# Nine cross-engine semaphores of the norm, attention and feed-forward handshakes start at one, with their waits moved up to match

A Trainium2 kernel in raw Bass, reviewed for correctness before it was run.

## The reference

~~~python
import jax, jax.numpy as jnp
from jax import lax
import numpy as np
D_MODEL = 2048
BATCH = 1
SEQ = 256
DEPTH = 2
CHUNK = 64
Q_BLOCK = 128
SB_HEADS = 8
SB_HEAD_DIM = 128
SB_WIDTH = SB_HEADS * SB_HEAD_DIM
MLA_HEADS = 8
MLA_NOPE = 128
MLA_ROPE = 64
MLA_V = 128
MLA_Q_LORA = 768
MLA_KV_LORA = 512
ROPE_THETA = 10000.0
D_FF = 5632
CONV_WIDTH = 3
EPS = 1e-6
IN_SPLITS = [SB_WIDTH, SB_WIDTH, SB_WIDTH, MLA_Q_LORA, MLA_KV_LORA, MLA_ROPE, D_MODEL, D_MODEL]
IN_COLS = int(sum(IN_SPLITS))
kernel_name = "hybrid_stickbreak_mla_convffn"
def rms_norm(x, g):
    xf = x.astype(jnp.float32)
    y = xf * lax.rsqrt(jnp.mean(xf * xf, axis=-1, keepdims=True) + EPS)
    return (y * g.astype(jnp.float32)).astype(x.dtype)
def rope_tables(seq, dim, dtype):
    inv = 1.0 / (ROPE_THETA ** (jnp.arange(0, dim, 2, dtype=jnp.float32) / dim))
    ang = jnp.arange(seq, dtype=jnp.float32)[:, None] * inv[None, :]
    return jnp.cos(ang).astype(dtype), jnp.sin(ang).astype(dtype)
def apply_rope(x, cos, sin):
    x1, x2 = jnp.split(x, 2, axis=-1)
    return jnp.concatenate([x1 * cos - x2 * sin, x1 * sin + x2 * cos], axis=-1)
def to_heads(t, n_heads):
    b, s, _ = t.shape
    return t.reshape(b, s, n_heads, -1).transpose(0, 2, 1, 3)
def from_heads(t):
    b, h, s, d = t.shape
    return t.transpose(0, 2, 1, 3).reshape(b, s, h * d)
def stick_breaking_attention(q, k, v):
    s_len = q.shape[2]
    scale = q.shape[-1] ** -0.5
    outs = []
    for blk in range(s_len // Q_BLOCK):
        q0 = blk * Q_BLOCK
        end = q0 + Q_BLOCK
        z = jnp.einsum('bhqd,bhkd->bhqk', q[:, :, q0:end], k[:, :, :end]).astype(jnp.float32) * scale
        qpos = q0 + jnp.arange(Q_BLOCK)[:, None]
        kpos = jnp.arange(end)[None, :]
        mask = kpos < qpos
        log_fail = jnp.where(mask, jax.nn.log_sigmoid(-z), 0.0)
        suffix = lax.cumsum(log_fail, axis=3, reverse=True) - log_fail
        a = jnp.where(mask, jnp.exp(jax.nn.log_sigmoid(z) + suffix), 0.0)
        outs.append(jnp.einsum('bhqk,bhkd->bhqd', a.astype(v.dtype), v[:, :, :end]))
    return jnp.concatenate(outs, axis=2)
def latent_attention(q_nope, q_rope, k_nope, k_rope, v):
    s_len = q_nope.shape[2]
    scale = (MLA_NOPE + MLA_ROPE) ** -0.5
    outs = []
    for blk in range(s_len // Q_BLOCK):
        q0 = blk * Q_BLOCK
        end = q0 + Q_BLOCK
        s_nope = jnp.einsum('bhqd,bhkd->bhqk', q_nope[:, :, q0:end], k_nope[:, :, :end])
        s_rope = jnp.einsum('bhqd,bkd->bhqk', q_rope[:, :, q0:end], k_rope[:, :end])
        s = (s_nope.astype(jnp.float32) + s_rope.astype(jnp.float32)) * scale
        qchunk = (q0 + jnp.arange(Q_BLOCK))[:, None] // CHUNK
        kchunk = jnp.arange(end)[None, :] // CHUNK
        s = jnp.where(kchunk <= qchunk, s, -jnp.inf)
        p = jax.nn.softmax(s, axis=-1)
        outs.append(jnp.einsum('bhqk,bhkd->bhqd', p.astype(v.dtype), v[:, :, :end]))
    return jnp.concatenate(outs, axis=2)
def causal_depthwise_conv(u, w, b):
    s_len = u.shape[1]
    up = jnp.pad(u, ((0, 0), (CONV_WIDTH - 1, 0), (0, 0)))
    acc = b + w[0] * up[:, 0:s_len]
    for i in range(1, CONV_WIDTH):
        acc = acc + w[i] * up[:, i:i + s_len]
    return acc
def hybrid_layer(x, cos, sin, norm1_g, w_in, b_gate, q_norm_g, w_uq, kv_norm_g, w_ukv,
                 w_proj_sb, w_proj_mla, w_out, norm2_g, w_up, conv_w, conv_b, w_down):
    b, s, _ = x.shape
    h = rms_norm(x, norm1_g)
    proj = h @ w_in
    cuts = [int(c) for c in np.cumsum(IN_SPLITS)[:-1]]
    sb_q, sb_k, sb_v, c_q, c_kv, k_rope, g_sb, g_mla = jnp.split(proj, cuts, axis=-1)
    o_sb = stick_breaking_attention(to_heads(sb_q, SB_HEADS), to_heads(sb_k, SB_HEADS),
                                    to_heads(sb_v, SB_HEADS))
    o_sb = from_heads(o_sb)
    q = to_heads(rms_norm(c_q, q_norm_g) @ w_uq, MLA_HEADS)
    q_nope, q_rope = q[..., :MLA_NOPE], apply_rope(q[..., MLA_NOPE:], cos, sin)
    kv = to_heads(rms_norm(c_kv, kv_norm_g) @ w_ukv, MLA_HEADS)
    k_nope, v = kv[..., :MLA_NOPE], kv[..., MLA_NOPE:]
    k_rope = apply_rope(k_rope, cos, sin)
    o_mla = from_heads(latent_attention(q_nope, q_rope, k_nope, k_rope, v))
    gate_sb = jax.nn.sigmoid(g_sb + b_gate[:D_MODEL])
    gate_mla = jax.nn.sigmoid(g_mla + b_gate[D_MODEL:])
    mixed = gate_sb * (o_sb @ w_proj_sb) + gate_mla * (o_mla @ w_proj_mla)
    x = x + mixed @ w_out
    h = rms_norm(x, norm2_g)
    u = causal_depthwise_conv(h @ w_up, conv_w, conv_b)
    gate, val = jnp.split(u, 2, axis=-1)
    x = x + (jax.nn.silu(gate) * val) @ w_down
    return x
def setup_inputs(seed: int = 0) -> dict:
    key = jax.random.key(seed)
    ks = jax.random.split(key, 20)
    f32 = jnp.float32
    def w(k, shape, fan_in):
        return jax.random.normal(k, shape, f32) * (fan_in ** -0.5)
    def gain(k, shape):
        return 1.0 + 0.02 * jax.random.normal(k, shape, f32)
    return {
        "x": jax.random.normal(ks[0], (BATCH, SEQ, D_MODEL), f32),
        "norm1_g": gain(ks[1], (DEPTH, D_MODEL)),
        "w_in": w(ks[2], (DEPTH, D_MODEL, IN_COLS), D_MODEL),
        "b_gate": 0.02 * jax.random.normal(ks[3], (DEPTH, 2 * D_MODEL), f32),
        "q_norm_g": gain(ks[4], (DEPTH, MLA_Q_LORA)),
        "w_uq": w(ks[5], (DEPTH, MLA_Q_LORA, MLA_HEADS * (MLA_NOPE + MLA_ROPE)), MLA_Q_LORA),
        "kv_norm_g": gain(ks[6], (DEPTH, MLA_KV_LORA)),
        "w_ukv": w(ks[7], (DEPTH, MLA_KV_LORA, MLA_HEADS * (MLA_NOPE + MLA_V)), MLA_KV_LORA),
        "w_proj_sb": w(ks[8], (DEPTH, SB_WIDTH, D_MODEL), SB_WIDTH),
        "w_proj_mla": w(ks[9], (DEPTH, MLA_HEADS * MLA_V, D_MODEL), MLA_HEADS * MLA_V),
        "w_out": w(ks[10], (DEPTH, D_MODEL, D_MODEL), D_MODEL),
        "norm2_g": gain(ks[11], (DEPTH, D_MODEL)),
        "w_up": w(ks[12], (DEPTH, D_MODEL, 2 * D_FF), D_MODEL),
        "conv_w": w(ks[13], (DEPTH, CONV_WIDTH, 2 * D_FF), CONV_WIDTH),
        "conv_b": 0.02 * jax.random.normal(ks[14], (DEPTH, 2 * D_FF), f32),
        "w_down": w(ks[15], (DEPTH, D_FF, D_MODEL), D_FF),
        "final_g": gain(ks[16], (D_MODEL,)),
    }
def reference(x, norm1_g, w_in, b_gate, q_norm_g, w_uq, kv_norm_g, w_ukv, w_proj_sb,
              w_proj_mla, w_out, norm2_g, w_up, conv_w, conv_b, w_down, final_g):
    cos, sin = rope_tables(x.shape[1], MLA_ROPE, x.dtype)
    for l in range(DEPTH):
        x = hybrid_layer(x, cos, sin, norm1_g[l], w_in[l], b_gate[l], q_norm_g[l], w_uq[l],
                         kv_norm_g[l], w_ukv[l], w_proj_sb[l], w_proj_mla[l], w_out[l],
                         norm2_g[l], w_up[l], conv_w[l], conv_b[l], w_down[l])
    return rms_norm(x, final_g)
_drawn_inputs = setup_inputs
def setup_inputs(seed=0):
    import zlib
    import numpy as np
    out = dict(_drawn_inputs(seed))
    spreads = {}
    factors = {'norm1_g': 4.087,
     'b_gate': 8.0,
     'q_norm_g': 8.0,
     'kv_norm_g': 8.0,
     'norm2_g': 2.808,
     'conv_b': 2.821,
     'final_g': 2.899}
    for name, (base, spread) in spreads.items():
        noise = np.random.default_rng([zlib.crc32(name.encode()), seed]).standard_normal(out[name].shape)
        drawn = base * np.exp(spread * noise) if base else spread * noise
        out[name] = __import__('jax').numpy.asarray(drawn.astype(out[name].dtype))
    for name, factor in factors.items():
        out[name] = (out[name] * factor).astype(out[name].dtype)
    return out
~~~

## The kernel before

This version passed the check below.

Parts that the change does not touch are left out, as marked.

~~~python
from contextlib import ExitStack, contextmanager
import numpy as np
import concourse.bass as bass
from concourse import mybir
F32 = mybir.dt.float32
F32R = mybir.dt.float32r
ALU = mybir.AluOpType
ACT = mybir.ActivationFunctionType
AX = mybir.AxisListType
P = 128
L = 2
D = 2048
S = 256
DT = D // P
HEADS = 8
ROPE = 64
CQ, CKV = 768, 512
CQT, CKVT = CQ // P, CKV // P
FF = 5632
EPS = 1e-6
SB_SCALE = float(P) ** -0.5
MLA_SCALE = float(P + ROPE) ** -0.5
MASKED = -1e38
PARTS = (4, 4, 3)
RAW = 4
HIS = 4
AHEAD = 3
BANKS = 4
HALVES = 480
TILES = 272
CHUNKS = L * HALVES // 2
HALF_CREDIT = 8
TILE_CREDIT = 4
ACT_CREDIT = 4
N1, N2, KVG, QG, BG, CONV = 0, 16, 32, 36, 42, 74
PCOLS = CONV + 32 * sum(PARTS)
COS, SIN, KEEP, SBNEG, MNEG, TRI, NEG, ONE, EYE = 0, 256, 512, 896, 1280, 1664, 1792, 1920, 2048
CCOLS = 2176
class Count:
    def __init__(self):
        self.const, self.terms = 0, []
    def at(self, k=0, div=1, mul=1, plus=0):
        v = ((self.const + k) // div) * mul + plus
        for reg, per in self.terms:
            assert per % div == 0
            v = reg * (per // div * mul) + v
# ... lines 47 to 62 left out
def trunk(nc, x_in, stream, params, consts, y_out):
    ctx = ExitStack()
    with ctx:
# ... lines 66 to 82 left out
        sbqk, r2 = new("sbqk", [P, 16, S])
        osb = at("osb", [P, HEADS, 2 * S], F32R, r2)
        hf = at("hf", [P, 2, 4, S], F32, r2 + 4 * 4 * (S + 8))
        uconv = at("uconv", [P, 4, S + 8], F32, r2)
# ... lines 87 to 90 left out
        mqk, r4 = new("mqk", [P, 16, S])
        omla = at("omla", [P, HEADS, 2 * S], F32R, r4)
        qr, _ = new("qr", [P, HEADS // 2, S])
        kr, _ = new("kr", [P, S])
        mv, r5 = new("mv", [P, 2, 1024])
# ... lines 96 to 103 left out
        sp, o = new("sp", [P, 384])
        rstd = at("rstd", [P, S], F32, o)
        wgt, o = new("wgt", [P, 384])
        sqsum = at("sqsum", [P, S], F32, o)
# ... lines 108 to 120 left out
        def bank(name):
            return ctx.enter_context(nc.psum_tensor(name, [P, 512], F32))
        res = [bank(f"res{b}") for b in range(BANKS)]
        p_sb, p_ml, p_tr, p_st = bank("p_sb"), bank("p_ml"), bank("p_tr"), bank("p_st")
        def sem(name):
            return ctx.enter_context(nc.semaphore(name))
# ... lines 127 to 134 left out
        x_done = sem("x_done")
        dve_step, act_step, pool_step = sem("dve_step"), sem("act_step"), sem("pool_step")
        sq_ready = sem("sq_ready")
        sq_added = sem("sq_added")
        sum_done = sem("sum_done")
        rstd_ready = sem("rstd_ready")
        rstd_used = sem("rstd_used")
        norm_f32 = sem("norm_f32")
        norm_hi = sem("norm_hi")
        h_ready = sem("h_ready")
# ... lines 145 to 149 left out
        k_staged, staged = sem("k_staged"), sem("staged")
        z_done, ln_done, sp_ready, p_done = sem("z_done"), sem("ln_done"), sem("sp_ready"), sem("p_done")
        logw_ready, w_ready, osb_done = sem("logw_ready"), sem("w_ready"), sem("osb_done")
        osb_hi, osb_free = sem("osb_hi"), sem("osb_free")
        s_done, max_ready, exp_done, prob_ready = sem("s_done"), sem("max_ready"), sem("exp_done"), sem("prob_ready")
        tr_done, tr_copied, om_done = sem("tr_done"), sem("tr_copied"), sem("om_done")
        om_hi, om_free = sem("om_hi"), sem("om_free")
        sig_done, psb_gated, mix_f32, mix_hi, mix_ready = (
            sem("sig_done"), sem("psb_gated"), sem("mix_f32"), sem("mix_hi"), sem("mix_ready"))
        tap2_done, conv_done, silu_done, ffn_f32, ffn_hi, ffn_ready = (
            sem("tap2_done"), sem("conv_done"), sem("silu_done"), sem("ffn_f32"), sem("ffn_hi"), sem("ffn_ready"))
        SUMS = 4
        SQUARES = CKVT + CQT + 2 * DT
# ... lines 163 to 175 left out
                sp_.dma_start(raw[:, s, :, :], stream[CHUNKS + s]).then_inc(landed[s], 16)
            for q in range(4):
                sp_.wait_ge(x_done, q + 1)
                sp_.dma_start(y_out[:, 4 * q:4 * q + 4, :], x[:, 4 * q:4 * q + 4, :]).then_inc(y_out_sem, 16)
            sp_.wait_ge(y_out_sem, 64)
            for s in range(RAW):
                sp_.wait_ge(landed[s], 16 * (CHUNKS // RAW + (s < 2)))
        @block.tensor
        def _(pe):
            U, T, HD = Count(), Count(), Count()
            pe.sem_inc(halves_used, HALF_CREDIT)
            def half_ready():
                pe.wait_ge(split_done, U.at(1))
            def w_tile(idx):
                u = U.const
                return hi[:, u % HIS, idx, :], lo[:, u // 2 % RAW, 8 * (u % 2) + idx, :]
            def gemm(seq, nk, moving, ready=None, last_tile_inc=1, last_half_inc=1):
                for s, (m, k) in enumerate(seq):
                    idx = s % 8
                    if idx == 0:
                        half_ready()
                    if k == 0:
                        pe.wait_ge(tiles_free, T.at(m + 1))
# ... lines 199 to 226 left out
                            pe.matmul(out[:, :], a_hi, w_hi, start=(k == 0), stop=False, skip_group_check=True)
                            a = pe.matmul(out[:, :], a_lo, w_hi, start=False, stop=False, skip_group_check=True)
                            b = pe.matmul(out[:, :], a_hi, w_lo, start=False, stop=(k == nk - 1), skip_group_check=True)
                            if blk == 1 and j == 1:
                                a.then_inc(halves_used, 1)
                            if k == nk - 1:
                                b.then_inc(tiles_done, 1)
                    U.up()
                T.up(2)
            def norm_sum(number, squares):
                pe.wait_ge(sq_added, squares)
                pe.wait_ge(rstd_ready, number)
                pe.matmul(p_st[:, 0:S], c_(ONE), sqsum[:, :], start=True, stop=True).then_inc(sum_done, 1)
            def H(k):
                return h[:, k, :]
            def C(k):
                return chl[:, k, :]
            def B(k):
                return blend[:, k, :]
            def attention_scores(i, e):
                pe.wait_ge(k_staged, HD.at(1))
                pe.wait_ge(osb_free, HD.at())
                q = sbqk[:, bass.ds(i * 4 + 2 * e, 1), :].rearrange("p a t -> p (a t)")
                pe.matmul(p_sb[:, 0:S], k_st[:, 0:P], q, start=True, stop=True, skip_group_check=True)
                pe.matmul(p_sb[:, S:384], k_st[:, P:S], q[:, P:S], start=False, stop=True,
                          skip_group_check=True).then_inc(z_done, 1)
                pe.wait_ge(staged, HD.at(1))
                pe.wait_ge(om_free, HD.at())
                kn = mqk[:, bass.ds(i * 4 + 2 * e + 1, 1), :].rearrange("p a t -> p (a t)")
                r = slice(64 * e, 64 * e + 64)
                pe.matmul(p_ml[:, 0:P], qn_st[:, 0:P], kn[:, 0:P], start=True, stop=False, skip_group_check=True)
                pe.matmul(p_ml[:, 0:P], qr_st[r, 0:P], kr[r, 0:P], start=False, stop=True, skip_group_check=True)
                pe.matmul(p_ml[:, P:384], qn_st[:, P:S], kn, start=False, stop=False, skip_group_check=True)
                pe.matmul(p_ml[:, P:384], qr_st[r, P:S], kr[r, :], start=False, stop=True,
                          skip_group_check=True).then_inc(s_done, 1)
            def attention_weights():
                pe.wait_ge(sp_ready, HD.at(1))
                pe.matmul(p_sb[:, 0:S], c_(TRI), sp[:, 0:S], start=False, stop=True, skip_group_check=True)
                pe.matmul(p_sb[:, P:S], c_(NEG), sp[:, S:384], start=False, stop=True, skip_group_check=True)
# ... lines 266 to 271 left out
            def attention_values():
# ... lines 273 to 278 left out
                pe.matmul(p_ml[:, P:S], mv_st[:, 1, :], probT[:, S:384], start=False, stop=True,
                          skip_group_check=True).then_inc(om_done, 1)
                HD.up()
            four = blocked(16, 4)
            pe.wait_ge(const_in, 32)
            with loop(pe, L, (U, HALVES), (T, TILES), (HD, HEADS)) as l:
# ... lines 285 to 311 left out
                T.up(12)
                with loop(pe, HEADS // 2, (U, 16), (T, 8), (HD, 2)) as i:
                    for e in range(2):
                        gemm(four[:16], 16, H)
                        attention_scores(i, e)
                        gemm(four[16:48], 16, H)
                        attention_weights()
                        gemm(four[48:], 16, H)
                        attention_values()
                        T.up(4)
                with loop(pe, 4, (U, 8), (T, 8)):
                    pe.wait_ge(osb_free, l * HEADS + HEADS)
                    gemm(blocked(8, 4), 8, lambda k: osb[:, k, :])
                    T.up(4)
                    pe.wait_ge(om_free, l * HEADS + HEADS)
                    gemm(blocked(8, 4), 8, lambda k: omla[:, k, :])
                    T.up(4)
                with loop(pe, 4, (U, 8), (T, 4)):
                    gemm(four, 16, B, lambda k: pe.wait_ge(mix_ready, l * DT + (k + 4)))
                    T.up(4)
                norm_sum(l * SUMS + 3, l * SQUARES + DT + CKVT + CQT + DT)
                done = 0
                for part, groups in enumerate(PARTS):
                    with loop(pe, groups, (U, 16), (T, 8)):
                        for _ in range(2):
                            gemm(four, 16, H, second_h if part == 0 else None)
# ... lines 338 to 352 left out
        def _(act):
            U, T, HD, N, G, FT, FP, SQ = (Count() for _ in range(8))
# ... lines 355 to 364 left out
                    U.up()
            def take(last=1):
                act.wait_ge(tiles_done, T.at(1))
                act.wait_ge(tiles_free, T.at(3))
                act.activation(tmp[:, T.const % 2, :], res[T.const % BANKS][:, S:2 * S], ACT.Copy).then_inc(tmp_ready, last)
                T.up(last)
            def square(src):
                act.wait_ge(sq_added, SQ.at(-1))
                act.activation(sq[:, SQ.const % 2, :], src, ACT.Square).then_inc(sq_ready, 1)
                SQ.up()
            def make_rstd(n):
                act.wait_ge(sum_done, N.at(1))
                act.wait_ge(rstd_used, N.at())
                act.activation(rstd[:, :], p_st[:, 0:S], ACT.Ln, scale=1.0 / n, bias=cst_eps).then_inc(act_step, 1)
                N.up()
                act.wait_ge(act_step, STEP.at(1))
                STEP.up()
                act.activation(rstd[:, :], rstd[:, :], ACT.Exp, scale=-0.5).then_inc(rstd_ready, 1)
            def norm_hi_quads(l, first):
                for q in range(4):
                    act.wait_ge(norm_f32, l * 8 + (first + q + 1))
                    act.activation(h[:, 4 * q:4 * q + 4, 0:S], hf[:, q % 2, :, :], ACT.Copy).then_inc(norm_hi, 1)
            STEP = Count()
            cst_eps = EPS
            act.wait_ge(x_in_sem, 64)
            act.activation(sq[:, 0, :], x[:, 0, :], ACT.Square).then_inc(sq_ready, 1)
            SQ.up()
            act.activation(sq[:, 1, :], x[:, 1, :], ACT.Square).then_inc(sq_ready, 1)
            SQ.up()
            for k in range(2, DT):
                square(x[:, k, :])
            for k in range(AHEAD):
                split(k)
            act.wait_ge(const_in, 32)
            act.activation(stat[:, 6:7], stat_seed(cst), ACT.Exp)
            with loop(act, L, (U, HALVES), (T, TILES), (HD, HEADS), (N, SUMS), (G, DT), (FT, 2 * FF // P),
                      (FP, FF // P), (SQ, SQUARES), (STEP, ACT_STEPS)) as l:
                act.wait_ge(norm_f32, l * 8)
                act.activation(norms[:, :], par[:, bass.ds(l * PCOLS, BG)], ACT.Copy).then_inc(params_in, 1)
                make_rstd(D)
                norm_hi_quads(l, 0)
                with loop(act, 4, (U, 8), (T, 4)):
                    halves(6)
                    split()
                    take()
                    take()
                    U.up()
                    split()
                    take()
# ... lines 414 to 474 left out
                    split()
                    U.up()
                    while at_tile < 12 and 6 * (at_tile + 1) <= 8 * (u + 1):
                        take()
                        at_tile += 1
                with loop(act, HEADS // 2, (U, 16), (T, 8), (HD, 2), (STEP, 4)) as i:
                    act.wait_ge(tiles_free, T.at(TILE_CREDIT))
                    act.activation(bias8[:, :], par[:, bass.ds(l * PCOLS + i * 8 + BG, 8)], ACT.Copy).then_inc(bias_in, 1)
                    for e in range(2):
                        split()
                        U.up()
                        act.wait_ge(z_done, HD.at())
                        k = sbqk[:, bass.ds(i * 4 + 2 * e + 1, 1), :].rearrange("p a t -> p (a t)")
                        act.activation(k_st[:, :], k, ACT.Copy, scale=SB_SCALE).then_inc(k_staged, 1)
                        split()
                        U.up()
                        split()
                        U.up()
                        act.wait_ge(z_done, HD.at(1))
                        act.activation(sp[:, :], p_sb[:, 0:384], ACT.Abs).then_inc(act_step, 1)
                        act.wait_ge(act_step, STEP.at(1))
                        act.activation(sp[:, :], sp[:, :], ACT.Exp, scale=-1.0).then_inc(act_step, 1)
                        act.wait_ge(act_step, STEP.at(2))
                        STEP.up(2)
                        act.activation(sp[:, :], sp[:, :], ACT.Ln, bias=1.0).then_inc(ln_done, 1)
                        split()
                        U.up()
                        act.wait_ge(max_ready, HD.at(1))
                        act.activation(prob[:, 0:P], prob[:, 0:P], ACT.Exp, bias=stat[:, 2:3], accum_out=stat[:, 4:5])
                        act.activation(prob[:, P:384], prob[:, P:384], ACT.Exp, bias=stat[:, 3:4],
                                       accum_out=stat[:, 5:6]).then_inc(exp_done, 1)
                        halves(2)
# ... lines 507 to 510 left out
                        act.activation(probT[:, :], p_tr[:, 0:384], ACT.Copy).then_inc(tr_copied, 1)
                        take()
                        take()
                        U.up()
                        split()
                        take()
                        take()
                        U.up()
                        act.wait_ge(osb_done, HD.at(1))
                        act.activation(osb[:, bass.ds(i * 2 + e, 1), 0:S].rearrange("p a t -> p (a t)"),
                                       p_sb[:, 0:S], ACT.Copy).then_inc(osb_hi, 1)
                        act.wait_ge(om_done, HD.at(1))
                        act.activation(omla[:, bass.ds(i * 2 + e, 1), 0:S].rearrange("p a t -> p (a t)"),
                                       p_ml[:, 0:S], ACT.Copy).then_inc(om_hi, 1)
                        HD.up()
                act.wait_ge(tiles_free, T.at(TILE_CREDIT))
                act.activation(stat[:, 6:7], stat_seed(cst), ACT.Sigmoid)
                with loop(act, 4, (U, 8), (T, 8), (G, 4)) as i:
                    for m in range(4):
                        if m < 2:
                            halves(1)
                        g = gates[:, bass.ds(i * 8 + 2 * m, 2), :].rearrange("p a t -> p (a t)")
                        act.activation(sig[:, m, :], g, ACT.Sigmoid).then_inc(sig_done, 1)
# ... lines 534 to 556 left out
                    for m in range(4) if squares else ():
                        act.wait_ge(tiles_free, T.at(TILE_CREDIT - 3 + m))
                        square(x[:, bass.ds(i * 4 + m, 1), :].rearrange("p a t -> p (a t)"))
                with loop(act, 4, (U, 8), (T, 4), (SQ, 4)) as i:
                    residual_tiles(i, True)
                make_rstd(D)
                norm_hi_quads(l, 4)
                act.activation(stat[:, 6:7], stat_seed(cst), ACT.Silu)
                groups_done = 0
                for groups in PARTS:
                    with loop(act, groups, (U, 16), (T, 8), (FT, 8), (FP, 4)) as i:
                        act.wait_ge(conv_done, FT.at())
                        act.activation(taps[:, :], par[:, bass.ds(l * PCOLS + i * 32 + (CONV + 32 * groups_done), 32)],
                                       ACT.Copy).then_inc(taps_in, 1)
                        act.wait_ge(taps_in, FT.at(0, 8, 1, 1))
                        def tap2(j, m, dst):
                            act.wait_ge(tiles_free, FTT(T, m))
                            act.activation(dst[:, m, :], uconv[:, m, 2:2 + S], ACT.Identity,
                                           scale=taps[:, 4 * j + 2:4 * j + 3],
                                           bias=taps[:, 4 * j + 3:4 * j + 4]).then_inc(tap2_done, 1)
                            FT.up()
                        def silu(m):
                            act.wait_ge(conv_done, FT.at(m - 3))
                            act.activation(fgate[:, m, :], fgate[:, m, :], ACT.Silu).then_inc(silu_done, 1)
                        halves(6)
                        for pair in range(2):
                            split()
                            take()
                            take()
                            U.up()
                        act.wait_ge(ffn_ready, FP.at(ACT_CREDIT))
                        for m in range(4):
                            tap2(m, m, fgate)
                        halves(2)
# ... lines 591 to 616 left out
                                U.up()
                            for m in range(4):
                                act.wait_ge(tiles_free, T.at(TILE_CREDIT - 3 + m))
                                square(x[:, 4 * i + m, :])
                act.activation(stat[:, 6:7], stat_seed(cst), ACT.Exp)
            make_rstd(D)
        @block.vector
        def _(dve):
            U, T, HD, N, G, FT, FP, STEP = (Count() for _ in range(8))
            dve.sem_inc(tiles_free, TILE_CREDIT)
            dve.sem_inc(ffn_ready, ACT_CREDIT)
            def step(ins):
                ins.then_inc(dve_step, 1)
                STEP.up()
                dve.wait_ge(dve_step, STEP.at())
            def split(k=AHEAD):
                u = U.const + k
                part = slice(8 * (u % 2), 8 * (u % 2) + 8)
                dve.wait_ge(hi_done, U.at(k + 1))
                dve.tensor_tensor(lo[:, u // 2 % RAW, part, :], raw[:, u // 2 % RAW, part, :],
                                  hi[:, u % HIS, :, :].bitcast(F32), ALU.subtract).then_inc(split_done, 1)
            def halves(n):
                for _ in range(n):
                    split()
                    U.up()
            def join(dst, last=1):
                dve.wait_ge(tmp_ready, T.at(1))
                dve.tensor_tensor(dst, res[T.const % BANKS][:, 0:S], tmp[:, T.const % 2, :], ALU.add).then_inc(tiles_free, last)
                T.up(last)
            def norm_quads(l, first, gain):
                def scale_quad(q):
                    if q >= 2:
                        dve.wait_ge(h_ready, l * 8 + (first + q - 1))
                    for m in range(4):
                        ins = dve.scalar_tensor_tensor(out=hf[:, q % 2, m, :], in0=x[:, 4 * q + m, :],
                                                       scalar=norms[:, gain + 4 * q + m:gain + 4 * q + m + 1],
                                                       in1=rstd[:, :], op0=ALU.mult, op1=ALU.mult)
                    ins.then_inc(norm_f32, 1)
                def low_quad(q):
                    dve.wait_ge(norm_hi, l * 8 + (first + q + 1))
                    dve.tensor_tensor(h[:, 4 * q:4 * q + 4, S:2 * S], hf[:, q % 2, :, :],
                                      h[:, 4 * q:4 * q + 4, 0:S].bitcast(F32), ALU.subtract).then_inc(h_ready, 1)
                scale_quad(0)
                for q in range(4):
                    if q < 3:
                        scale_quad(q + 1)
                    low_quad(q)
                N.up()
                dve.sem_inc(rstd_used, 1)
            for k in range(AHEAD):
                split(k)
            dve.wait_ge(const_in, 32)
            with loop(dve, L, (U, HALVES), (T, TILES), (HD, HEADS), (N, SUMS), (G, DT), (FT, 2 * FF // P),
                      (FP, FF // P), (STEP, DVE_STEPS)) as l:
                dve.wait_ge(params_in, l + 1)
                dve.wait_ge(rstd_ready, N.at(1))
                norm_quads(l, 0, N1)
                with loop(dve, 4, (U, 8), (T, 4)) as i:
                    halves(6)
                    for pair in range(2):
                        split()
                        for m in range(2):
                            join(sbqk[:, bass.ds(i * 4 + 2 * pair + m, 1), :].rearrange("p a t -> p (a t)"))
                        U.up()
                def value_tiles(dst, cg, n):
                    halves(n)
                    for blk in range(2):
                        dve.wait_ge(tmp_ready, T.at(1))
                        dve.tensor_copy(dst[:, blk, 512 * cg + S:512 * cg + 2 * S],
                                        res[T.const % BANKS][:, S:2 * S]).then_inc(tiles_free, 1)
                        T.up()
                def norm_c(first, n, gain):
                    dve.wait_ge(rstd_ready, N.at(1))
                    for k in range(n):
                        ins = dve.scalar_tensor_tensor(out=craw[:, first + k, :], in0=craw[:, first + k, :],
                                                       scalar=norms[:, gain + k:gain + k + 1], in1=rstd[:, :],
                                                       op0=ALU.mult, op1=ALU.mult)
                    ins.then_inc(c_f32, 1)
                    N.up()
                def low_c(first, n, number):
                    dve.wait_ge(c_hi, number)
                    dve.sem_inc(rstd_used, 1)
                    dve.tensor_tensor(chl[:, first:first + n, S:2 * S], craw[:, first:first + n, :],
                                      chl[:, first:first + n, 0:S].bitcast(F32), ALU.subtract).then_inc(c_ready, 1)
                for cg in range(2):
                    value_tiles(v, cg, 8)
# ... lines 703 to 736 left out
                for u in range(10):
                    split()
                    U.up()
                    while at_tile < 12 and 6 * (at_tile + 1) <= 8 * (u + 1):
                        join(mqk[:, 2 * at_tile, :] if at_tile < HEADS else qr[:, at_tile - HEADS, :])
                        at_tile += 1
                with loop(dve, HEADS // 2, (U, 16), (T, 8), (HD, 2), (STEP, 2 * DVE_HEAD_STEPS)) as i:
                    for e in range(2):
                        def gate_tile(m):
# ... lines 746 to 781 left out
                        U.up()
                        for out, o_hi, done, free in ((osb, osb_hi, p_sb, osb_free), (omla, om_hi, p_ml, om_free)):
                            dve.wait_ge(o_hi, HD.at(1))
                            o = out[:, bass.ds(i * 2 + e, 1), :]
# ... lines 786 to 789 left out
                with loop(dve, 4, (U, 8), (T, 8), (G, 4), (STEP, 8)) as i:
# ... lines 791 to 809 left out
                    for m in range(4):
                        dve.wait_ge(mix_hi, G.at(1))
                        b = blend[:, bass.ds(i * 4 + m, 1), :]
                        step(dve.tensor_tensor(b[:, :, S:2 * S].rearrange("p a t -> p (a t)"), pmla[:, m, :],
                                               b[:, :, 0:S].bitcast(F32).rearrange("p a t -> p (a t)"),
                                               ALU.subtract))
                        dve.sem_inc(mix_ready, 1)
                        G.up()
                def residual_tiles(i, nhalves=6):
# ... lines 819 to 821 left out
                        for m in range(2):
                            k = i * 4 + (2 * pair + m)
                            xt = x[:, bass.ds(k, 1), :].rearrange("p a t -> p (a t)")
                            dve.wait_ge(tmp_ready, T.at(1))
                            step(dve.tensor_tensor(xt, xt, tmp[:, T.const % 2, :], ALU.add))
                            dve.tensor_tensor(xt, res[T.const % BANKS][:, 0:S], xt, ALU.add).then_inc(tiles_free, 1)
                            T.up()
                        U.up()
                with loop(dve, 4, (U, 8), (T, 4), (STEP, 4)) as i:
                    residual_tiles(i)
                step(dve.memset(uconv[:, :, 0:2], 0.0))
                dve.wait_ge(rstd_ready, N.at(1))
                norm_quads(l, 4, N2)
                for groups in PARTS:
                    with loop(dve, groups, (U, 16), (T, 8), (FT, 8), (FP, 4), (STEP, 12)) as i:
                        def conv(j, m, dst):
                            dve.wait_ge(tap2_done, FT.at(1))
                            step(dve.scalar_tensor_tensor(out=dst[:, m, :], in0=uconv[:, m, 1:1 + S],
                                                          scalar=taps[:, 4 * j + 1:4 * j + 2], in1=dst[:, m, :],
                                                          op0=ALU.mult, op1=ALU.add))
                            dve.scalar_tensor_tensor(out=dst[:, m, :], in0=uconv[:, m, 0:S],
                                                     scalar=taps[:, 4 * j:4 * j + 1], in1=dst[:, m, :],
                                                     op0=ALU.mult, op1=ALU.add).then_inc(conv_done, 1)
                            FT.up()
                        halves(6)
                        for pair in range(2):
# ... lines 848 to 853 left out
                            conv(m, m, fgate)
                        U.up()
                        halves(5)
                        for pair in range(2):
                            split()
                            for m in range(2):
                                join(uconv[:, 2 * pair + m, 2:2 + S])
                            U.up()
                        for m in range(4):
                            conv(4 + m, m, fval)
                        for m in range(4):
                            dve.wait_ge(conv_done, FT.at(m - 3))
                            dve.wait_ge(silu_done, FP.at(m + 1))
                            dve.tensor_tensor(fgate[:, m, :], fgate[:, m, :], fval[:, m, :], ALU.mult).then_inc(ffn_f32, 1)
                        for m in range(4):
                            dve.wait_ge(ffn_hi, FP.at(1))
                            b = blend[:, bass.ds(i * 4 + m, 1), :]
                            step(dve.tensor_tensor(b[:, :, S:2 * S].rearrange("p a t -> p (a t)"), fgate[:, m, :],
                                                   b[:, :, 0:S].bitcast(F32).rearrange("p a t -> p (a t)"),
                                                   ALU.subtract))
                            dve.sem_inc(ffn_ready, 1)
                            FP.up()
                    if groups == 4:
                        with loop(dve, 4, (U, 8), (T, 4), (STEP, 4)) as i:
                            residual_tiles(i)
                    else:
                        for i in range(4):
                            residual_tiles(i, 4)
            dve.wait_ge(rstd_ready, N.at(1))
            for q in range(4):
                for k in range(4 * q, 4 * q + 4):
                    ins = dve.scalar_tensor_tensor(out=x[:, k, :], in0=x[:, k, :],
                                                   scalar=par[:, L * PCOLS + k:L * PCOLS + k + 1], in1=rstd[:, :],
                                                   op0=ALU.mult, op1=ALU.mult)
                ins.then_inc(x_done, 1)
        @block.gpsimd
        def _(pool):
            SQ, N, HD, G, STEP = (Count() for _ in range(5))
            def step(ins):
                ins.then_inc(pool_step, 1)
                STEP.up()
                pool.wait_ge(pool_step, STEP.at())
            def add_squares(n):
                pool.wait_ge(sum_done, N.at())
                N.up()
                pool.wait_ge(sq_ready, SQ.at(2))
                pool.tensor_tensor(sqsum[:, :], sq[:, 0, :], sq[:, 1, :], ALU.add).then_inc(sq_added, 2)
                SQ.up(2)
                for _ in range(n - 2):
                    pool.wait_ge(sq_ready, SQ.at(1))
                    pool.wait_ge(sq_added, SQ.at())
                    pool.tensor_tensor(sqsum[:, :], sqsum[:, :], sq[:, SQ.const % 2, :], ALU.add).then_inc(sq_added, 1)
                    SQ.up()
            def rotate(t):
                for q in range(0, P, 32):
                    o = q ^ 32
                    step(pool.tensor_tensor(swap[q:q + 32, :], t[o:o + 32, :], cst[o:o + 32, SIN:SIN + S], ALU.mult))
                step(pool.tensor_tensor(t, t, c_(COS, S), ALU.mult))
                pool.tensor_tensor(t, t, swap[:, :], ALU.add).then_inc(rope_done, 1)
            add_squares(DT)
            pool.wait_ge(const_in, 32)
            with loop(pool, L, (SQ, SQUARES), (N, SUMS), (HD, HEADS), (G, DT), (STEP, POOL_STEPS)) as l:
                T0 = l * TILES + TILE_CREDIT
                add_squares(CKVT)
                add_squares(CQT)
                pool.wait_ge(sq_added, SQ.at())
                pool.wait_ge(tiles_free, T0 + 32)
                rotate(kr[:, :])
                for p in range(HEADS // 2):
                    pool.wait_ge(tiles_free, T0 + (44 + HEADS + p + 1))
                    pool.wait_ge(rope_done, l * 5 + (p + 1))
                    rotate(qr[:, p, :])
                with loop(pool, HEADS // 2, (HD, 2)) as i:
                    for e in range(2):
                        def head_cols(t, b):
                            return t[:, b, bass.ds(i * (2 * P) + e * P, P)]
                        pool.wait_ge(om_done, HD.at())
                        pool.tensor_copy(qn_st[:, :], mqk[:, bass.ds(i * 4 + 2 * e, 1), :].rearrange("p a t -> p (a t)"))
                        if e == 0:
                            pool.wait_ge(rope_done, l * 5 + 5)
                            pool.tensor_copy(qr_st[:, :], qr[:, bass.ds(i, 1), :].rearrange("p a t -> p (a t)"))
                        for b in range(2):
                            pool.tensor_copy(v_st[:, b, :], head_cols(v, b))
                            ins = pool.tensor_copy(mv_st[:, b, :], head_cols(mv, b))
                        ins.then_inc(staged, 1)
                        HD.up()
                with loop(pool, 4, (G, 4)) as i:
                    for m in range(4):
                        pool.wait_ge(sig_done, G.at(1))
                        pool.wait_ge(tiles_free, T0 + (i * 8 + (88 + m + 1)))
                        pool.tensor_tensor(psb[:, m, :], psb[:, m, :], sig[:, m, 0:S], ALU.mult).then_inc(psb_gated, 1)
                        G.up()
                add_squares(DT)
                add_squares(DT)
ACT_STEPS = 4 + 2 * HEADS
DVE_HEAD_STEPS = 4
DVE_STEPS = 4 * 2 * DVE_HEAD_STEPS + 4 * 8 + 16 + 1 + 11 * 12 + 3 * 16
POOL_STEPS = 5 * 5
# ... lines 952 to 968 left out
def _layer_stream(w_in, w_uq, w_ukv, w_psb, w_pmla, w_out, w_up, w_down):
    cut = np.cumsum([0, 1024, 1024, 1024, CQ, CKV, ROPE, D, D])
    q, k, v, cq, ckv, kr, gs, gm = (w_in[:, a:b] for a, b in zip(cut[:-1], cut[1:]))
    pair = lambda a, b: np.stack([a.reshape(len(a), -1, P), b.reshape(len(b), -1, P)], 2).reshape(len(a), -1)
    uq = w_uq.reshape(CQ, HEADS, P + ROPE)
    ukv = w_ukv.reshape(CKV, HEADS, 2, P)
    parts = [
        _blocked(pair(q, k)), _rows(v), _blocked(ckv), _blocked(cq[:, :512]),
# ... lines 977 to 995 left out
def _consts():
# ... lines 997 to 999 left out
    c[:, COS:COS + S] = np.tile(np.cos(ang).T, (4, 1))
    c[:, SIN:SIN + S] = np.tile(np.concatenate([np.sin(ang).T, -np.sin(ang).T]), (2, 1))
# ... lines 1002 to 1014 left out
def kernel(x, norm1_g, w_in, b_gate, q_norm_g, w_uq, kv_norm_g, w_ukv, w_proj_sb, w_proj_mla, w_out,
# ... lines 1016 to 1034 left out
    args = [nc.dram_tensor(n, t.shape, F32, kind="ExternalInput").ap() for n, t in ins.items()]
    y = nc.dram_tensor("y_t", (P, DT, S), F32, kind="ExternalOutput").ap()
# ... lines 1037 to 1041 left out
~~~

## The change

Several handshakes wait on their first trip for a count of zero. The change has the engine that owns each such semaphore raise it once by `ONE_UP` at the start of its stream, and moves every wait on it up by the same amount. The first trip then waits for a real increment and later trips keep their meaning. The local alias `cst_eps` is also dropped in favour of `EPS`.

~~~diff
--- before.py
+++ after.py
@@ -31,8 +31,9 @@
 CHUNKS = L * HALVES // 2
 HALF_CREDIT = 8
 TILE_CREDIT = 4
 ACT_CREDIT = 4
+ONE_UP = 1
 N1, N2, KVG, QG, BG, CONV = 0, 16, 32, 36, 42, 74
 PCOLS = CONV + 32 * sum(PARTS)
 COS, SIN, KEEP, SBNEG, MNEG, TRI, NEG, ONE, EYE = 0, 256, 512, 896, 1280, 1664, 1792, 1920, 2048
 CCOLS = 2176
@@ -183,8 +184,10 @@
         @block.tensor
         def _(pe):
             U, T, HD = Count(), Count(), Count()
             pe.sem_inc(halves_used, HALF_CREDIT)
+            for started in (z_done, om_done, sum_done):
+                pe.sem_inc(started, ONE_UP)
             def half_ready():
                 pe.wait_ge(split_done, U.at(1))
             def w_tile(idx):
                 u = U.const
@@ -234,9 +237,9 @@
                     U.up()
                 T.up(2)
             def norm_sum(number, squares):
                 pe.wait_ge(sq_added, squares)
-                pe.wait_ge(rstd_ready, number)
+                pe.wait_ge(rstd_ready, number + ONE_UP)
                 pe.matmul(p_st[:, 0:S], c_(ONE), sqsum[:, :], start=True, stop=True).then_inc(sum_done, 1)
             def H(k):
                 return h[:, k, :]
             def C(k):
@@ -244,15 +247,15 @@
             def B(k):
                 return blend[:, k, :]
             def attention_scores(i, e):
                 pe.wait_ge(k_staged, HD.at(1))
-                pe.wait_ge(osb_free, HD.at())
+                pe.wait_ge(osb_free, HD.at() + ONE_UP)
                 q = sbqk[:, bass.ds(i * 4 + 2 * e, 1), :].rearrange("p a t -> p (a t)")
                 pe.matmul(p_sb[:, 0:S], k_st[:, 0:P], q, start=True, stop=True, skip_group_check=True)
                 pe.matmul(p_sb[:, S:384], k_st[:, P:S], q[:, P:S], start=False, stop=True,
                           skip_group_check=True).then_inc(z_done, 1)
                 pe.wait_ge(staged, HD.at(1))
-                pe.wait_ge(om_free, HD.at())
+                pe.wait_ge(om_free, HD.at() + ONE_UP)
                 kn = mqk[:, bass.ds(i * 4 + 2 * e + 1, 1), :].rearrange("p a t -> p (a t)")
                 r = slice(64 * e, 64 * e + 64)
                 pe.matmul(p_ml[:, 0:P], qn_st[:, 0:P], kn[:, 0:P], start=True, stop=False, skip_group_check=True)
                 pe.matmul(p_ml[:, 0:P], qr_st[r, 0:P], kr[r, 0:P], start=False, stop=True, skip_group_check=True)
@@ -319,12 +322,12 @@
                         gemm(four[48:], 16, H)
                         attention_values()
                         T.up(4)
                 with loop(pe, 4, (U, 8), (T, 8)):
-                    pe.wait_ge(osb_free, l * HEADS + HEADS)
+                    pe.wait_ge(osb_free, l * HEADS + HEADS + ONE_UP)
                     gemm(blocked(8, 4), 8, lambda k: osb[:, k, :])
                     T.up(4)
-                    pe.wait_ge(om_free, l * HEADS + HEADS)
+                    pe.wait_ge(om_free, l * HEADS + HEADS + ONE_UP)
                     gemm(blocked(8, 4), 8, lambda k: omla[:, k, :])
                     T.up(4)
                 with loop(pe, 4, (U, 8), (T, 4)):
                     gemm(four, 16, B, lambda k: pe.wait_ge(mix_ready, l * DT + (k + 4)))
@@ -372,21 +375,21 @@
                 act.wait_ge(sq_added, SQ.at(-1))
                 act.activation(sq[:, SQ.const % 2, :], src, ACT.Square).then_inc(sq_ready, 1)
                 SQ.up()
             def make_rstd(n):
-                act.wait_ge(sum_done, N.at(1))
-                act.wait_ge(rstd_used, N.at())
-                act.activation(rstd[:, :], p_st[:, 0:S], ACT.Ln, scale=1.0 / n, bias=cst_eps).then_inc(act_step, 1)
+                act.wait_ge(sum_done, N.at(1) + ONE_UP)
+                act.wait_ge(rstd_used, N.at() + ONE_UP)
+                act.activation(rstd[:, :], p_st[:, 0:S], ACT.Ln, scale=1.0 / n, bias=EPS).then_inc(act_step, 1)
                 N.up()
                 act.wait_ge(act_step, STEP.at(1))
                 STEP.up()
                 act.activation(rstd[:, :], rstd[:, :], ACT.Exp, scale=-0.5).then_inc(rstd_ready, 1)
             def norm_hi_quads(l, first):
                 for q in range(4):
-                    act.wait_ge(norm_f32, l * 8 + (first + q + 1))
+                    act.wait_ge(norm_f32, l * 8 + (first + q + 1) + ONE_UP)
                     act.activation(h[:, 4 * q:4 * q + 4, 0:S], hf[:, q % 2, :, :], ACT.Copy).then_inc(norm_hi, 1)
             STEP = Count()
-            cst_eps = EPS
+            act.sem_inc(rstd_ready, ONE_UP)
             act.wait_ge(x_in_sem, 64)
             act.activation(sq[:, 0, :], x[:, 0, :], ACT.Square).then_inc(sq_ready, 1)
             SQ.up()
             act.activation(sq[:, 1, :], x[:, 1, :], ACT.Square).then_inc(sq_ready, 1)
@@ -398,9 +401,9 @@
             act.wait_ge(const_in, 32)
             act.activation(stat[:, 6:7], stat_seed(cst), ACT.Exp)
             with loop(act, L, (U, HALVES), (T, TILES), (HD, HEADS), (N, SUMS), (G, DT), (FT, 2 * FF // P),
                       (FP, FF // P), (SQ, SQUARES), (STEP, ACT_STEPS)) as l:
-                act.wait_ge(norm_f32, l * 8)
+                act.wait_ge(norm_f32, l * 8 + ONE_UP)
                 act.activation(norms[:, :], par[:, bass.ds(l * PCOLS, BG)], ACT.Copy).then_inc(params_in, 1)
                 make_rstd(D)
                 norm_hi_quads(l, 0)
                 with loop(act, 4, (U, 8), (T, 4)):
@@ -482,16 +485,16 @@
                     act.activation(bias8[:, :], par[:, bass.ds(l * PCOLS + i * 8 + BG, 8)], ACT.Copy).then_inc(bias_in, 1)
                     for e in range(2):
                         split()
                         U.up()
-                        act.wait_ge(z_done, HD.at())
+                        act.wait_ge(z_done, HD.at() + ONE_UP)
                         k = sbqk[:, bass.ds(i * 4 + 2 * e + 1, 1), :].rearrange("p a t -> p (a t)")
                         act.activation(k_st[:, :], k, ACT.Copy, scale=SB_SCALE).then_inc(k_staged, 1)
                         split()
                         U.up()
                         split()
                         U.up()
-                        act.wait_ge(z_done, HD.at(1))
+                        act.wait_ge(z_done, HD.at(1) + ONE_UP)
                         act.activation(sp[:, :], p_sb[:, 0:384], ACT.Abs).then_inc(act_step, 1)
                         act.wait_ge(act_step, STEP.at(1))
                         act.activation(sp[:, :], sp[:, :], ACT.Exp, scale=-1.0).then_inc(act_step, 1)
                         act.wait_ge(act_step, STEP.at(2))
@@ -518,9 +521,9 @@
                         U.up()
                         act.wait_ge(osb_done, HD.at(1))
                         act.activation(osb[:, bass.ds(i * 2 + e, 1), 0:S].rearrange("p a t -> p (a t)"),
                                        p_sb[:, 0:S], ACT.Copy).then_inc(osb_hi, 1)
-                        act.wait_ge(om_done, HD.at(1))
+                        act.wait_ge(om_done, HD.at(1) + ONE_UP)
                         act.activation(omla[:, bass.ds(i * 2 + e, 1), 0:S].rearrange("p a t -> p (a t)"),
                                        p_ml[:, 0:S], ACT.Copy).then_inc(om_hi, 1)
                         HD.up()
                 act.wait_ge(tiles_free, T.at(TILE_CREDIT))
@@ -564,9 +567,9 @@
                 act.activation(stat[:, 6:7], stat_seed(cst), ACT.Silu)
                 groups_done = 0
                 for groups in PARTS:
                     with loop(act, groups, (U, 16), (T, 8), (FT, 8), (FP, 4)) as i:
-                        act.wait_ge(conv_done, FT.at())
+                        act.wait_ge(conv_done, FT.at() + ONE_UP)
                         act.activation(taps[:, :], par[:, bass.ds(l * PCOLS + i * 32 + (CONV + 32 * groups_done), 32)],
                                        ACT.Copy).then_inc(taps_in, 1)
                         act.wait_ge(taps_in, FT.at(0, 8, 1, 1))
                         def tap2(j, m, dst):
@@ -575,9 +578,9 @@
                                            scale=taps[:, 4 * j + 2:4 * j + 3],
                                            bias=taps[:, 4 * j + 3:4 * j + 4]).then_inc(tap2_done, 1)
                             FT.up()
                         def silu(m):
-                            act.wait_ge(conv_done, FT.at(m - 3))
+                            act.wait_ge(conv_done, FT.at(m - 3) + ONE_UP)
                             act.activation(fgate[:, m, :], fgate[:, m, :], ACT.Silu).then_inc(silu_done, 1)
                         halves(6)
                         for pair in range(2):
                             split()
@@ -624,8 +627,10 @@
         def _(dve):
             U, T, HD, N, G, FT, FP, STEP = (Count() for _ in range(8))
             dve.sem_inc(tiles_free, TILE_CREDIT)
             dve.sem_inc(ffn_ready, ACT_CREDIT)
+            for started in (rstd_used, osb_free, om_free, norm_f32, conv_done):
+                dve.sem_inc(started, ONE_UP)
             def step(ins):
                 ins.then_inc(dve_step, 1)
                 STEP.up()
                 dve.wait_ge(dve_step, STEP.at())
@@ -668,9 +673,9 @@
             dve.wait_ge(const_in, 32)
             with loop(dve, L, (U, HALVES), (T, TILES), (HD, HEADS), (N, SUMS), (G, DT), (FT, 2 * FF // P),
                       (FP, FF // P), (STEP, DVE_STEPS)) as l:
                 dve.wait_ge(params_in, l + 1)
-                dve.wait_ge(rstd_ready, N.at(1))
+                dve.wait_ge(rstd_ready, N.at(1) + ONE_UP)
                 norm_quads(l, 0, N1)
                 with loop(dve, 4, (U, 8), (T, 4)) as i:
                     halves(6)
                     for pair in range(2):
@@ -685,9 +690,9 @@
                         dve.tensor_copy(dst[:, blk, 512 * cg + S:512 * cg + 2 * S],
                                         res[T.const % BANKS][:, S:2 * S]).then_inc(tiles_free, 1)
                         T.up()
                 def norm_c(first, n, gain):
-                    dve.wait_ge(rstd_ready, N.at(1))
+                    dve.wait_ge(rstd_ready, N.at(1) + ONE_UP)
                     for k in range(n):
                         ins = dve.scalar_tensor_tensor(out=craw[:, first + k, :], in0=craw[:, first + k, :],
                                                        scalar=norms[:, gain + k:gain + k + 1], in1=rstd[:, :],
                                                        op0=ALU.mult, op1=ALU.mult)
@@ -829,9 +834,9 @@
                         U.up()
                 with loop(dve, 4, (U, 8), (T, 4), (STEP, 4)) as i:
                     residual_tiles(i)
                 step(dve.memset(uconv[:, :, 0:2], 0.0))
-                dve.wait_ge(rstd_ready, N.at(1))
+                dve.wait_ge(rstd_ready, N.at(1) + ONE_UP)
                 norm_quads(l, 4, N2)
                 for groups in PARTS:
                     with loop(dve, groups, (U, 16), (T, 8), (FT, 8), (FP, 4), (STEP, 12)) as i:
                         def conv(j, m, dst):
@@ -861,9 +866,9 @@
                             U.up()
                         for m in range(4):
                             conv(4 + m, m, fval)
                         for m in range(4):
-                            dve.wait_ge(conv_done, FT.at(m - 3))
+                            dve.wait_ge(conv_done, FT.at(m - 3) + ONE_UP)
                             dve.wait_ge(silu_done, FP.at(m + 1))
                             dve.tensor_tensor(fgate[:, m, :], fgate[:, m, :], fval[:, m, :], ALU.mult).then_inc(ffn_f32, 1)
                         for m in range(4):
                             dve.wait_ge(ffn_hi, FP.at(1))
@@ -878,9 +883,9 @@
                             residual_tiles(i)
                     else:
                         for i in range(4):
                             residual_tiles(i, 4)
-            dve.wait_ge(rstd_ready, N.at(1))
+            dve.wait_ge(rstd_ready, N.at(1) + ONE_UP)
             for q in range(4):
                 for k in range(4 * q, 4 * q + 4):
                     ins = dve.scalar_tensor_tensor(out=x[:, k, :], in0=x[:, k, :],
                                                    scalar=par[:, L * PCOLS + k:L * PCOLS + k + 1], in1=rstd[:, :],
@@ -893,9 +898,9 @@
                 ins.then_inc(pool_step, 1)
                 STEP.up()
                 pool.wait_ge(pool_step, STEP.at())
             def add_squares(n):
-                pool.wait_ge(sum_done, N.at())
+                pool.wait_ge(sum_done, N.at() + ONE_UP)
                 N.up()
                 pool.wait_ge(sq_ready, SQ.at(2))
                 pool.tensor_tensor(sqsum[:, :], sq[:, 0, :], sq[:, 1, :], ALU.add).then_inc(sq_added, 2)
                 SQ.up(2)
@@ -926,9 +931,9 @@
                 with loop(pool, HEADS // 2, (HD, 2)) as i:
                     for e in range(2):
                         def head_cols(t, b):
                             return t[:, b, bass.ds(i * (2 * P) + e * P, P)]
-                        pool.wait_ge(om_done, HD.at())
+                        pool.wait_ge(om_done, HD.at() + ONE_UP)
                         pool.tensor_copy(qn_st[:, :], mqk[:, bass.ds(i * 4 + 2 * e, 1), :].rearrange("p a t -> p (a t)"))
                         if e == 0:
                             pool.wait_ge(rope_done, l * 5 + 5)
                             pool.tensor_copy(qr_st[:, :], qr[:, bass.ds(i, 1), :].rearrange("p a t -> p (a t)"))
~~~

## The check

The check is the build for the chip, then a run in the instruction-level simulator with its race detector on. The run must end, and the outputs must be finite and agree with the reference within bounds. The ways it can end:

A. it passes
B. a data race: two accesses to the same memory (SBUF, PSUM or DRAM) that nothing orders, a PSUM bank conflict among them
C. a semaphore race: a wait that different increments can meet, or an increment or clear that is not ordered with a wait and can change what the wait sees
D. deadlock or hang: instructions wait on each other for ever, whether the build finds the cycle, the simulator stops, or the run times out
E. NaN or inf turns up in an output or on the way
F. wrong values: finite, but they differ from the reference by more than the check allows
G. a read of memory that was never written or still holds another tile's data, or an access out of bounds
H. the build refuses the kernel: no space, an operand or instruction that the hardware rules do not allow, or a check of the builder such as low-precision accumulation
I. the chip stops the program with an error

## The review, before the run

The arithmetic and memory operations do not change. What matters is whether each seeded semaphore has exactly one seed, from its usual producer, and whether every wait on it moved. A wait left behind would pass one event early. A wait moved without a seed would hang.

**Seeds.**
- PE raises `z_done`, `om_done` and `sum_done`, which its matmuls increment.
- ACT raises `rstd_ready`, which the `Exp` in `make_rstd` increments.
- DVE raises `rstd_used`, `osb_free`, `om_free`, `norm_f32` and `conv_done`, all incremented by DVE.

No semaphore gains a second producing engine. Each seed stands before its engine's first wait and outside all loops, so it fires once and cannot join a cycle. The form matches `pe.sem_inc(halves_used, HALF_CREDIT)` and `dve.sem_inc(tiles_free, TILE_CREDIT)`, which already passed. A sequencer increment is no completion signal for earlier engine work (the Trainium skill, "PSUM — Partial Sum Buffer"), but these seeds stand for no work.

**`sum_done`.** `make_rstd` waits for `N.at(1) + ONE_UP`, so the first norm needs 2: the seed and matmul 1. `add_squares` waits for `N.at() + ONE_UP`, so first 1, then 2 before `sqsum` is rewritten. Both moved.

**`rstd_ready`.** `norm_sum` waits for `number + ONE_UP`. The DVE waits are at layer start, in `norm_c`, before `N2` and at the final scaling, and all four carry `+ ONE_UP`. Number 0 is met by the ACT seed. Number 1 needs the first `Exp`, so `p_st` is not overwritten early.

**`rstd_used`.** There is one wait, `N.at() + ONE_UP`. DVE adds one per norm in `norm_quads` and `low_c`, four a layer, which equals `SUMS`.

**`norm_f32`.** Layer start waits for `l * 8 + ONE_UP`, and the quads for `l * 8 + (first + q + 1) + ONE_UP`. DVE adds eight a layer. For l=1 the layer-start wait is 9, meaning all eight quads of layer 0 before `norms` is rewritten. `norm_hi` and `h_ready` are not seeded, and their waits correctly stay.

**`z_done`.** ACT restages `k_st` at `HD.at() + ONE_UP` and reads `p_sb` at `HD.at(1) + ONE_UP`. For head 0 these are 1 and 2. The second still needs the score matmul.

**`om_done`.** Pool restages at `HD.at() + ONE_UP`, and ACT reads `p_ml` at `HD.at(1) + ONE_UP`. Staging for head h therefore still follows the value matmul of head h-1.

**`osb_free`, `om_free`.** The two waits in `attention_scores` moved, and so did the two projection waits, now `l * HEADS + HEADS + ONE_UP`. Layer 0 waits for 9: the seed plus eight heads.

**`conv_done`.** The ACT reload of `taps` waits for `FT.at() + ONE_UP`; for the second group that is 9, all eight convolutions of the first. `silu` moved. The DVE product waits for `FT.at(m - 3) + ONE_UP`, with `FT.const` at 8, giving 6 to 9: the seed plus convolutions 5 to 8.

**Names, build and ranges.** `ONE_UP` is distinct from the column offset `ONE` = 1920. `cst_eps` has no other visible use, and `EPS` is the same float. The new waits are register expressions plus an integer, like `l * HEADS + HEADS`. `conv_done` ends at 177, below counts such as `tiles_free` that already work.

**Numerics, layout and memory.** No operand, shape, bank or buffer changes. On the first trip the new waits only add order; later ones name the same event as before.

**Least trust.** The omitted DVE attention section deserves it most. An unmoved wait on `z_done` or `om_done` there would pass a head early. Its visible neighbours hand over through `ln_done`, `sp_ready`, `max_ready` and `osb_hi`, and every visible wait on the nine names moved, so nothing points to one.

Chances: A 0.91, B 0.03, C 0.02, D 0.02, E 0.003, F 0.007, G 0.002, H 0.007, I 0.001.

Forecast: A

## The result

The version passed the check.

## Which parts matter

Each of these was run through the same check:

- the change without its part at lines 385 to 493 (from `act.wait_ge(norm_f32, l * 8 + (first + q + 1))`) of the kernel before: deadlocked ("DeadlockException: Deadlock detected! / simulate(): machine quiescent with 17 timeline(s) still parked — deadlock: /   core 0 I-11186: parked on SemWait { wait: SyncWait { sync_type: semaphore, id: 106, ant_name: Some("halves_used"), wait_mode: sem_ge_reg, wait_value: None, wait_reg: Some("SP_tmp_139") }, receive_overhead_ns: 0 }")
- the change without its part at lines 865 to 930 (from `dve.wait_ge(conv_done, FT.at(m - 3))`) of the kernel before: failed with a data race ("RaceCondition: Single-core race (core 0) / WRITE(qn_st_75) without proper synchronization with prior op WRITE(qn_st_75) which is Pool instruction #59, but this WRITE is only synchronized with Pool instructions through #58. / Prior Instruction I-10857 :  PL TensorCopy out=[dt.float32@qn_st_75_set:[[256, 128], [1, 256]]] in=[dt.float32@mqk_66_set:R[Pool_tmp_10864][[4096, 128], [1, 256]]] ")

## Why

The check passed. Three things are to be checked for each seeded name: one seed, no wait left at its old value, and a producer that can still reach its first real increment. Two runs with a part left out show two ways of breaking that.

**Seed of `rstd_ready`.** The part at lines 385 to 493 holds `act.sem_inc(rstd_ready, ONE_UP)`, two `norm_f32` waits and the two `z_done` waits of ACT. Without it the run deadlocked.
- Code order on PE: in `norm_sum`, `pe.wait_ge(rstd_ready, number + ONE_UP)` stands before the matmul with `.then_inc(sum_done, 1)`. The call visible for the fourth norm uses `l * SUMS + 3`. The first call is among lines left out; by that pattern its number is 0, so PE needs 1.
- Code order on ACT: `act.wait_ge(sum_done, N.at(1) + ONE_UP)` stands before the `Exp` with `.then_inc(rstd_ready, 1)`. On the first norm it needs 2, and the PE seed gives only 1.
- PE waits for ACT's `Exp`, and ACT waits for PE's matmul. DVE then stops at `rstd_ready`, needing 2. Pool stops in its second `add_squares`, needing `sum_done` at 2.

The tool text names only a wait on `halves_used` with register `SP_tmp_139`. It also counts "17 timeline(s) still parked". That wait reads as a downstream one: after the opening credit, the printed increment of `halves_used` is on a PE weight matmul, which a stopped PE does not issue. The cycle above comes from the code; the message does not print it.

**Wait on `om_done` in Pool.** The part at lines 865 to 930 holds four moved waits: `conv_done` and the final `rstd_ready` on DVE, and `sum_done` and `om_done` on Pool. The seeds stayed, so each wait could pass one event early. The run reported a write of `qn_st` against an earlier Pool write of `qn_st`.
- With the change, head 1 needs `om_done` at 2: the seed plus head 0's value matmul.
- That matmul follows `pe.wait_ge(staged, HD.at(1))`, and `staged` is raised by the last copy of head 0's staging. So the one wait orders head 1's copies after PE's reads and also after Pool's own earlier copies.
- With the old wait, head 1 needs only 1, which the seed supplies. In this run the detector did not take Pool program order in place of the wait. The Trainium skill, "GPSIMD Engine Reference", says consecutive Pool instructions are no barrier between the cores, though the hazard it states is a read of partitions that another core wrote, and the `qn_st` copies write the same partitions each time. The early wait also lets head 1's copies overwrite tiles that PE may still be reading for head 0.

The numbers #58 and #59 are not tied to a trip here.

**Early `sum_done` in the same run.** The first three `add_squares` stand before the `qn_st` copies in Pool's stream, yet no race on `sqsum` came first. For the second of them the code offers a cover: Pool also waits for `sq_ready`. Apart from the sixteen squares before the loop, ACT's visible squares stand after `make_rstd(D)`, which waited for the first `sum_done`. The lines with the next squares are left out, so this is inference.

**Not settled.** In the first run the layer-start `norm_f32` wait stands before `make_rstd` and asked for zero on its only trip, and the other unmoved `norm_f32` wait and the `z_done` waits stand behind the stopped `make_rstd`, so the run says nothing about them. In the second run `conv_done` and the final `rstd_ready` come after the reported race. Leaving out the other seeds, or raising a seed from a second engine, was not run.

## On a chip

No chip run is shown, so the pass settles the semaphore counts and the ordering that the race detector models, not timing on silicon. The Trainium skill, "PSUM — Partial Sum Buffer", says a sequencer increment does not signal that earlier engine work is complete. From the code, the new `sem_inc` seeds are safe in that respect because they stand for no work.

## The review in hindsight

The forecast was right. The deciding step was its rule at the start: "A wait left behind would pass one event early. A wait moved without a seed would hang." The two runs with a part left out failed in those two ways. It then applied the rule name by name with numbers, which closed both cases: "Number 0 is met by the ACT seed" for `rstd_ready`, and "Staging for head h therefore still follows the value matmul of head h-1" for `om_done`.

One account was right but could have said more. For `om_done` it considered PE's use of the staged tiles, but not that the same wait orders Pool's writes of one head after its own writes of the previous head. The second run reported two Pool writes of `qn_st`, which Pool writes once a head. The visible lines show it: between the `qn_st` copies of heads 0 and 1, the `om_done` wait is Pool's only wait that reaches past head 0's copies.

## What to carry to other kernels

When a semaphore gets an initial count, list every wait on it on every engine and move all of them by that count. In the runs here, leaving out a part with one seed deadlocked, and leaving out a part with four moved waits gave a data race. Ask also which same-engine accesses a cross-engine wait orders; on Pool, program order does not order one core against another, and the race detector here did not accept it between two Pool writes of one tile. A deadlock message may name a waiter far downstream, so look for the cycle in the code.
